# Scaled batched matrix product with a shared weight plus an addend

A Trainium2 kernel in Tile, and a series of changes to it. Each change is traced through the code, then its result is given.

The kernel computes scale * (x @ weight) + add_value over 64 row tiles of 128 rows, with K = 1024 and N = 768. The sync queue walks `STREAM`, loading x into 16 slots of `xs`, loading the weight and the addends into 32 slots of `ao`, and storing finished tiles from the same `ao` slots. ScalarE and Pool copy x as bf16 into two `va` buffers, VectorE transposes these as fp32 pairs into `xt`, and TensorE multiplies `xt` by `w_bf`, the bf16 cast of the weight, into four PSUM buffers of `mm`. VectorE then scales each pair of products and adds the addend in place in `ao`; Pool stores two tiles of the first sixteen itself. The order between engines inside the critical section comes from hand-written semaphores: `x_sem`, `a_sem`, `w_sem`, `by_act`, `by_pool`, `turned`, `casts`, `done`, `made`, `o_sem` and `aside_sem`.

## The reference

~~~python
import numpy as np
def setup_inputs():
    batch, m, k, n = 16, 512, 1024, 768
    return {
        "x": np.random.randn(batch, m, k).astype(np.float32),
        "weight": np.random.randn(k, n).astype(np.float32),
        "scale": np.float32(0.1),
        "add_value": np.random.randn(batch, m, n).astype(np.float32),
    }
def reference(x: np.ndarray, weight: np.ndarray, scale: float,
              add_value: np.ndarray) -> np.ndarray:
    return (scale * np.matmul(x, weight) + add_value).astype(np.float32)
import numpy as _np_drawn
_drawn = setup_inputs
def setup_inputs():
    _np_drawn.random.seed(67363958)
    return _drawn()
~~~

## The kernel

This version passes the check below.

~~~python
import dataclasses
from contextlib import ExitStack
import concourse.bass as bass
import concourse.tile as tile
from concourse import mybir
from concourse._compat import with_exitstack
P = 128
G = 8
R = 16
X_SLOTS = 16
A_SLOTS = 32
CUT = 512
MM_BUFS = 4
XT_TILES = 4
VA_BUFS = 2
MOVE = 4
AHEAD = 4
HALF_BLOCK, PAST, SYNC_AT = 64, 4, 4
STREAM = [
    ("w", 0, 4), ("w", 4, 4), ("a", 0, 8),
    ("x", 8, 8), ("a", 8, 8), ("x", 16, 8), ("a", 16, 16), ("x", 24, 8),
    ("x", 32, 8), ("a+", 16, 16), ("o", 0, 8), ("o", 9, 6), ("a", 32, 8), ("x", 40, 8),
    ("a", 40, 8), ("x", 48, 8), ("o", 16, 8), ("o", 24, 8), ("a", 48, 8), ("x", 56, 4),
    ("x", 60, 4), ("a", 56, 8), ("o", 32, 16), ("o", 48, 12),
    ("o", 60, 4),
]
FIRST, ENDING = (0, 8), 48
PAIR, TURN_AT = slice(8, 16, 7), 2
BY_POOL = [(122, 6), (0, 98), (98, 24)]
@with_exitstack
def kernel_body(
    ctx: ExitStack,
    tc: tile.TileContext,
    x: bass.AP,
    weight: bass.AP,
    scale: float,
    add_value: bass.AP,
    out: bass.AP,
):
    nc = tc.nc
    bf16 = mybir.dt.bfloat16
    fp32 = mybir.dt.float32
    x_f = x.flatten_outer_dims()
    add_f = add_value.flatten_outer_dims()
    out_f = out.flatten_outer_dims()
    M, K = x_f.shape
    _, N = weight.shape
    T = M // P
    KC = K // (2 * P)
    KJ = 2 * KC
    x_v = x_f.rearrange("(g p t) k -> p g t k", p=P, t=R)
    add_v = add_f.rearrange("(g p t) n -> p g t n", p=P, t=R)
    out_v = out_f.rearrange("(g p t) n -> p g t n", p=P, t=R)
    w_v = weight.rearrange("(c p r) n -> p c (r n)", p=P, r=2)
    def rows(view, s, n):
        assert s // R == (s + n - 1) // R
        return view[:, s // R, s % R:s % R + n, :]
    psum = ctx.enter_context(
        tc.tile_pool(name="psum", bufs=1, space=bass.MemoryType.PSUM))
    xs = nc.alloc_sbuf_tensor("xs", [P, X_SLOTS, K], fp32).ap()
    const = ctx.enter_context(tc.tile_pool(name="const", bufs=1))
    ao = const.tile([P, A_SLOTS, N], fp32, name="ao")
    w_bf = const.tile([P, KJ, N], bf16, name="w_bf")
    va = [const.tile([P, MOVE * KC, 4, 64], bf16, name=f"va{i}") for i in range(VA_BUFS)]
    xt = const.tile([P, XT_TILES, KC, P], fp32, name="xt")
    mm = psum.tile([P, MM_BUFS, 1024], fp32, name="mm")
    end_sem = nc.alloc_semaphore("ending")
    w_sem = [tc.alloc_semaphore(f"w{i}") for i in range(2)]
    x_sem = [tc.alloc_semaphore(f"x{i}") for i in range(X_SLOTS // MOVE)]
    a_sem = tc.alloc_semaphore("a")
    o_sem = [tc.alloc_semaphore(f"o{i}") for i in range(2)]
    aside_sem = tc.alloc_semaphore("aside")
    by_act, by_pool, pool_go, turned, casts, done, made = (
        tc.alloc_semaphore(name)
        for name in ("by_act", "by_pool", "pool_go", "turned", "casts", "done", "made"))
    TURNED = MOVE * VA_BUFS
    MADE = TURNED + 2 + MM_BUFS - 2
    W_AT = A_SLOTS - KJ
    def slot(t):
        return t % A_SLOTS
    def store_pair(eng, p, n):
        assert PAIR.stop <= R and PAIR.stop <= A_SLOTS
        eng.dma_start(out_v[p:p + n, 0, PAIR, :], ao[p:p + n, PAIR, :]).then_inc(aside_sem, 16)
    def sync_engine(eng):
        groups, stores, known = 0, [], {}
        def need(sem, value):
            if known.get(sem, 0) < value:
                eng.wait_ge(sem, value)
                known[sem] = value
        for at, (op, s, n) in enumerate(STREAM):
            if at == SYNC_AT:
                eng.addr_align(HALF_BLOCK, offset=PAST, max_nops=0)
            last = s + n - 1
            if op == "w":
                dst = ao[:, W_AT + s:W_AT + s + n, :].rearrange("p (c r) n -> p c (r n)", r=2)
                move, sem = eng.dma_start(dst, w_v[:, s // 2:(s + n) // 2, :]), w_sem[s // 4]
            elif op == "x":
                k = s % X_SLOTS
                if last >= X_SLOTS:
                    moved = 8 * (last + 1 - X_SLOTS) // MOVE
                    need(by_act, moved)
                    need(by_pool, moved)
                move = eng.dma_start(xs[:, k:k + n, :], rows(x_v, s, n))
                sem = x_sem[k // MOVE]
            elif op == "a":
                if groups:
                    need(a_sem, 16 * groups)
                if last == A_SLOTS - 1:
                    need(casts, KJ)
                if s <= PAIR.start + A_SLOTS <= last:
                    need(aside_sem, 16 * len(BY_POOL))
                if s >= A_SLOTS:
                    i = next(j for j, (a, b) in enumerate(stores) if a <= last - 1 - A_SLOTS < a + b)
                    need(o_sem[i % 2], 16 * (i // 2 + 1))
                move = eng.dma_start(ao[:, slot(s):slot(s) + n, :], rows(add_v, s, n))
                sem = a_sem
                groups += 1
            elif op == "a+":
                need(a_sem, 16 * groups)
                eng.sem_inc(a_sem, 16 * (n // G - 1))
                groups += n // G - 1
                continue
            else:
                i = len(stores)
                if i > 1:
                    need(o_sem[i % 2], 16 * (i // 2))
                need(made, MADE + last + 1)
                move = eng.dma_start(rows(out_v, s, n), ao[:, slot(s):slot(s) + n, :])
                sem = o_sem[i % 2] if s < ENDING else end_sem
                stores.append((s, n))
            move.then_inc(sem, 16)
            if op == "x" and n == 2 * MOVE:
                eng.sem_inc(x_sem[k // MOVE + 1], 16)
    def mover(eng, copy, parity, count, go=None, first=0, turns=T // X_SLOTS):
        if go is None:
            eng.preload_act_table(mybir.ActivationFunctionType.Copy)
        with eng.Fori(16 * (first + 1), 16 * (first + turns) + 1, 16) as i:
            for q in range(X_SLOTS // MOVE):
                eng.wait_ge(x_sem[q], i)
                eng.wait_ge(turned, i + (4 * q - 12) if q < 3 else i)
                if go is not None:
                    eng.sem_inc(go, 1)
                k = MOVE * q
                src = xs[:, k:k + MOVE, :].rearrange("p i (c b k) -> p (i c) b k", b=4, k=64)
                for a in (parity, parity + 2):
                    for b in range(4):
                        copy(va[q % VA_BUFS][32 * b:32 * b + 32, :, a, :],
                             src[32 * a:32 * a + 32, :, b, :]).then_inc(count, 1)
    def vector_engine(eng):
        ao_g = ao.rearrange("p (g t) n -> p g t n", t=G)
        def cast_w(s, n):
            eng.wait_ge(w_sem[s // 4], 16)
            eng.tensor_copy(w_bf[:, s:s + n, :], ao[:, W_AT + s:W_AT + s + n, :]).then_inc(casts, n)
        def turn(move, half, moves=None):
            if half == 0:
                eng.wait_ge(by_act, moves)
                eng.wait_ge(by_pool, moves)
            q = 2 * half * KC
            eng.transpose(
                xt[:, 2 * half:2 * half + 2, :, :].rearrange("p i c m -> p (i c m)"),
                va[move % VA_BUFS][:, q:q + 2 * KC, :, :].bitcast(fp32).rearrange("p c a k -> p (c a k)"),
            ).then_inc(turned, 2)
        def finish(pair, at, products):
            eng.wait_ge(done, products)
            a = ao_g[:, at, 2 * pair:2 * pair + 2, :]
            q = 2 * (pair % 2)
            eng.scalar_tensor_tensor(
                a, mm[:, q:q + 2, 0:N], float(scale), a,
                op0=mybir.AluOpType.mult, op1=mybir.AluOpType.add).then_inc(made, 2)
        def group(i, at, last):
            eng.wait_ge(a_sem, i)
            for p in range(4):
                finish(p, at, i + (4 * p - 12) if p < 3 else i)
                if p < 2 or not last:
                    turn(1 if p < 2 else 0, p % 2, i + 8 if p == 2 else i)
        cast_w(0, 4)
        cast_w(4, 4)
        turn(0, 0, 8)
        turn(0, 1)
        with eng.Fori(16, 2 * T, 16) as i:
            group(i, bass.ds((i // 16 + A_SLOTS // G - 1) % (A_SLOTS // G), 1), False)
        s = slot(T - G) // G
        group(2 * T, slice(s, s + 1), True)
    def product(eng, acc, x_j, w_j, j):
        eng.ldweights(x_j, tile_position=(0, 0))
        for n0, n1 in ((0, CUT), (CUT, N)):
            m = eng.add_instruction(mybir.InstMatmult(
                start_tensor_calc=(j == 0), stop_tensor_calc=(j == KJ - 1),
                tile_size=(P, P), tile_position=(0, 0), ldweights=False,
                name=nc.get_next_instruction_name(), engine=eng.engine,
                ins=[eng.lower_ap(w_j[:, n0:n1]), eng.lower_ap(x_j, for_matmul_weights=True)],
                outs=[eng.lower_ap(acc[:, n0:n1])]))
        return m
    def tensor_engine(eng):
        eng.sem_inc(x_sem[1], 16)
        eng.sem_inc(turned, TURNED)
        eng.sem_inc(made, MADE)
        eng.wait_ge(casts, KJ)
        with eng.Fori(TURNED + 2, TURNED + 2 + T, XT_TILES) as i:
            for q in range(XT_TILES):
                if q % 2 == 0:
                    eng.wait_ge(turned, i + q if q else i)
                    eng.wait_ge(made, i + q if q else i)
                for j in range(KJ):
                    x2 = xt[:, q, j // 2, :].bitcast(bf16).rearrange("p (m r) -> p r m", r=2)
                    m = product(eng, mm[:, q, :], x2[:, j % 2, :], w_bf[:, j, :], j)
                if q % 2:
                    m.then_inc(done, 4)
    for eng in (nc.scalar, nc.vector):
        eng.addr_align(HALF_BLOCK, offset=PAST, max_nops=0)
    s, n = FIRST
    place = dataclasses.replace(xs[:, s:s + n, :], dep_tracking_offset=P * X_SLOTS * K)
    first = nc.sync.dma_start(place, rows(x_v, s, n))
    first.then_inc(x_sem[0], 16)
    tc.no_tile_sem_insts.add(first.ins.name)
    with tc.tile_critical(no_gpsimd_drain=True):
        sync_engine(nc.sync)
        mover(nc.scalar, nc.scalar.copy, 0, by_act)
        mover(nc.gpsimd, nc.gpsimd.tensor_copy, 1, by_pool, pool_go, 0, TURN_AT)
        nc.gpsimd.wait_ge(made, MADE + PAIR.stop)
        for p, n in BY_POOL:
            store_pair(nc.gpsimd, p, n)
        nc.gpsimd.addr_align(HALF_BLOCK, offset=PAST, max_nops=0)
        mover(nc.gpsimd, nc.gpsimd.tensor_copy, 1, by_pool, pool_go, TURN_AT, T // X_SLOTS - TURN_AT)
        vector_engine(nc.vector)
        tensor_engine(nc.tensor)
    ctx.close()
    tc.close()
    tc.compile()
    ending = 16 * sum(op == "o" and s >= ENDING for op, s, n in STREAM)
    nc.sync.wait_ge(end_sem, ending).then_inc(end_sem, -ending)
_INS = ['x', 'weight', 'scale', 'add_value']
_OUTS = [((16, 512, 768), 'float32')]
_NUMBERS = {'scale': 0.10000000149011612}
def kernel(**inputs):
    import numpy as _np
    import concourse.bacc as _bacc
    import concourse.tile as _tile
    from concourse import mybir as _mybir
    from concourse.bass_utils import run_bass_kernel_spmd as _run
    nc = _bacc.Bacc("TRN2", target_bir_lowering=False, num_devices=1)
    arrays, args = {}, []
    for name in _INS:
        if name in _NUMBERS:
            args.append(_NUMBERS[name])
            continue
        a = _np.ascontiguousarray(inputs[name])
        if a.dtype.kind in "iu":
            a = a.astype(_np.int64)
        arrays[f"in_{name}_dram"] = a
        args.append(nc.dram_tensor(f"in_{name}_dram", a.shape, _mybir.dt.from_np(a.dtype), kind="ExternalInput").ap())
    for i, (shape, dtype) in enumerate(_OUTS):
        dt = _mybir.dt.from_np(_np.dtype(dtype))
        args.append(nc.dram_tensor(f"out_{i}_dram", shape, dt, kind="ExternalOutput").ap())
    with _tile.TileContext(nc) as tc:
        kernel_body(tc, *args)
    r = _run(nc, [arrays], core_ids=[0])
    got = tuple(r.results[0][f"out_{i}_dram"] for i in range(len(_OUTS)))
    return got[0]
~~~

## The check

Each version is built for the chip and then run in the instruction-level simulator with its race detector on. The run must end, and the outputs must be finite and agree with the reference within bounds. A version can fail by a data race (a PSUM bank conflict among them), a semaphore race, a deadlock, NaN or inf, wrong values, a read of memory that it has not written, or a refusal by the build. The simulator fills memory that was never written with NaN and refuses most reads of bytes that still belong to an earlier tile. Tile gives a tile its slot at its first write; tiles of one tag take their slots in the order in which the code first writes them, while other ready work may be reordered; a deadlock over slots is found when the kernel is built.

## Change 1, to the kernel above

~~~diff
--- before.py
+++ after.py
@@ -15,17 +15,17 @@
 VA_BUFS = 2
 MOVE = 4
 AHEAD = 4
-HALF_BLOCK, PAST, SYNC_AT = 64, 4, 4
+HALF_BLOCK, PAST, SYNC_AT = 64, 4, 3
 STREAM = [
-    ("w", 0, 4), ("w", 4, 4), ("a", 0, 8),
+    ("w", 0, 8), ("a", 0, 8),
     ("x", 8, 8), ("a", 8, 8), ("x", 16, 8), ("a", 16, 16), ("x", 24, 8),
-    ("x", 32, 8), ("a+", 16, 16), ("o", 0, 8), ("o", 9, 6), ("a", 32, 8), ("x", 40, 8),
-    ("a", 40, 8), ("x", 48, 8), ("o", 16, 8), ("o", 24, 8), ("a", 48, 8), ("x", 56, 4),
+    ("x", 32, 8), ("a+", 16, 16), ("o", 0, 14), ("x", 40, 8), ("a", 32, 8),
+    ("x", 48, 8), ("a", 40, 8), ("o", 16, 8), ("o", 24, 8), ("a", 48, 8), ("x", 56, 4),
     ("x", 60, 4), ("a", 56, 8), ("o", 32, 16), ("o", 48, 12),
     ("o", 60, 4),
 ]
 FIRST, ENDING = (0, 8), 48
-PAIR, TURN_AT = slice(8, 16, 7), 2
+PAIR, TURN_AT = range(14, 16), 2
 BY_POOL = [(122, 6), (0, 98), (98, 24)]
 @with_exitstack
 def kernel_body(
@@ -51,7 +51,7 @@
     x_v = x_f.rearrange("(g p t) k -> p g t k", p=P, t=R)
     add_v = add_f.rearrange("(g p t) n -> p g t n", p=P, t=R)
     out_v = out_f.rearrange("(g p t) n -> p g t n", p=P, t=R)
-    w_v = weight.rearrange("(c p r) n -> p c (r n)", p=P, r=2)
+    w_v = weight.rearrange("(p r) n -> p r n", r=KJ)
     def rows(view, s, n):
         assert s // R == (s + n - 1) // R
         return view[:, s // R, s % R:s % R + n, :]
@@ -61,11 +61,11 @@
     const = ctx.enter_context(tc.tile_pool(name="const", bufs=1))
     ao = const.tile([P, A_SLOTS, N], fp32, name="ao")
     w_bf = const.tile([P, KJ, N], bf16, name="w_bf")
-    va = [const.tile([P, MOVE * KC, 4, 64], bf16, name=f"va{i}") for i in range(VA_BUFS)]
+    va = [const.tile([P, MOVE, 4, 2 * P], bf16, name=f"va{i}") for i in range(VA_BUFS)]
     xt = const.tile([P, XT_TILES, KC, P], fp32, name="xt")
     mm = psum.tile([P, MM_BUFS, 1024], fp32, name="mm")
     end_sem = nc.alloc_semaphore("ending")
-    w_sem = [tc.alloc_semaphore(f"w{i}") for i in range(2)]
+    w_sem = tc.alloc_semaphore("w")
     x_sem = [tc.alloc_semaphore(f"x{i}") for i in range(X_SLOTS // MOVE)]
     a_sem = tc.alloc_semaphore("a")
     o_sem = [tc.alloc_semaphore(f"o{i}") for i in range(2)]
@@ -80,7 +80,7 @@
         return t % A_SLOTS
     def store_pair(eng, p, n):
         assert PAIR.stop <= R and PAIR.stop <= A_SLOTS
-        eng.dma_start(out_v[p:p + n, 0, PAIR, :], ao[p:p + n, PAIR, :]).then_inc(aside_sem, 16)
+        eng.dma_start(out_v[p:p + n, 0, PAIR.start:PAIR.stop, :], ao[p:p + n, PAIR.start:PAIR.stop, :]).then_inc(aside_sem, 16)
     def sync_engine(eng):
         groups, stores, known = 0, [], {}
         def need(sem, value):
@@ -92,8 +92,7 @@
                 eng.addr_align(HALF_BLOCK, offset=PAST, max_nops=0)
             last = s + n - 1
             if op == "w":
-                dst = ao[:, W_AT + s:W_AT + s + n, :].rearrange("p (c r) n -> p c (r n)", r=2)
-                move, sem = eng.dma_start(dst, w_v[:, s // 2:(s + n) // 2, :]), w_sem[s // 4]
+                move, sem = eng.dma_start(ao[:, W_AT + s:W_AT + s + n, :], w_v[:, s:s + n, :]), w_sem
             elif op == "x":
                 k = s % X_SLOTS
                 if last >= X_SLOTS:
@@ -110,7 +109,8 @@
                 if s <= PAIR.start + A_SLOTS <= last:
                     need(aside_sem, 16 * len(BY_POOL))
                 if s >= A_SLOTS:
-                    i = next(j for j, (a, b) in enumerate(stores) if a <= last - 1 - A_SLOTS < a + b)
+                    t = max(t for t in range(s - A_SLOTS, last + 1 - A_SLOTS) if t not in PAIR)
+                    i = next(j for j, (a, b) in enumerate(stores) if a <= t < a + b)
                     need(o_sem[i % 2], 16 * (i // 2 + 1))
                 move = eng.dma_start(ao[:, slot(s):slot(s) + n, :], rows(add_v, s, n))
                 sem = a_sem
@@ -141,7 +141,7 @@
                 if go is not None:
                     eng.sem_inc(go, 1)
                 k = MOVE * q
-                src = xs[:, k:k + MOVE, :].rearrange("p i (c b k) -> p (i c) b k", b=4, k=64)
+                src = xs[:, k:k + MOVE, :].rearrange("p i (b k) -> p i b k", b=4)
                 for a in (parity, parity + 2):
                     for b in range(4):
                         copy(va[q % VA_BUFS][32 * b:32 * b + 32, :, a, :],
@@ -149,16 +149,16 @@
     def vector_engine(eng):
         ao_g = ao.rearrange("p (g t) n -> p g t n", t=G)
         def cast_w(s, n):
-            eng.wait_ge(w_sem[s // 4], 16)
+            eng.wait_ge(w_sem, 16)
             eng.tensor_copy(w_bf[:, s:s + n, :], ao[:, W_AT + s:W_AT + s + n, :]).then_inc(casts, n)
         def turn(move, half, moves=None):
             if half == 0:
                 eng.wait_ge(by_act, moves)
                 eng.wait_ge(by_pool, moves)
-            q = 2 * half * KC
+            i = slice(2 * half, 2 * half + 2)
             eng.transpose(
-                xt[:, 2 * half:2 * half + 2, :, :].rearrange("p i c m -> p (i c m)"),
-                va[move % VA_BUFS][:, q:q + 2 * KC, :, :].bitcast(fp32).rearrange("p c a k -> p (c a k)"),
+                xt[:, i, :, :].rearrange("p i c (a m) -> p i c a m", a=4),
+                va[move % VA_BUFS][:, i, :, :].bitcast(fp32).rearrange("p i a (k c) -> p i c a k", c=KC),
             ).then_inc(turned, 2)
         def finish(pair, at, products):
             eng.wait_ge(done, products)
~~~

This change regroups the contraction so partition p holds eight consecutive weight rows, with va, the copies and the transpose re-strided to match, and reorders STREAM with tiles 14 and 15 stored by Pool. Two things are to be checked: whether turn puts into xt the x columns that w_bf[:, j] multiplies, and whether each reload of an ao slot waits through o_sem or aside_sem for that slot's store.

`w_v` is now `weight.rearrange("(p r) n -> p r n", r=KJ)`, so partition p of `w_bf[:, j]` holds weight row 8p + j. The copies put x row 32a + p', column 256b + e, at partition 32b + p' of `va`, index a, element e. `turn` views fp32 pairs as `"p i a (k c) -> p i c a k"`, so block (i, c, a) is 32 partitions by the 32 pairs 4k + c. The Trainium skill, "VectorE: DVE Perf Modes", says the transpose works per 32×32 block. Partition p = 32b + k of `xt` receives columns 256b + 8k + 2c + r. `tensor_engine` takes c = `j // 2` and r = `j % 2`: column 8p + j, matching the weight.

Reload 32–39 has t = 7, in store 0, and waits `o_sem[0]` ≥ 16. Reload 40–47 has t = 13, also store 0, and contains 46, so it waits `aside_sem` ≥ 48: `BY_POOL` parts of 6, 98 and 24 partitions, all 128. Reload 48–55 waits `o_sem[1]` ≥ 16 for store 1; reload 56–63 waits `o_sem[0]` ≥ 32 for store 2. Each slot's store precedes its reload.

Verdict: it passes the check.

Result: the version passed the check.

## Change 2, to the kernel above

This one passes the check and is taken as given; a later change starts from it.

~~~diff
--- before.py
+++ after.py
@@ -15,9 +15,9 @@
 VA_BUFS = 2
 MOVE = 4
 AHEAD = 4
-HALF_BLOCK, PAST, SYNC_AT = 64, 4, 4
+HALF_BLOCK, PAST, SYNC_AT = 64, 4, 2
 STREAM = [
-    ("w", 0, 4), ("w", 4, 4), ("a", 0, 8),
+    ("a", 0, 8),
     ("x", 8, 8), ("a", 8, 8), ("x", 16, 8), ("a", 16, 16), ("x", 24, 8),
     ("x", 32, 8), ("a+", 16, 16), ("o", 0, 8), ("o", 9, 6), ("a", 32, 8), ("x", 40, 8),
     ("a", 40, 8), ("x", 48, 8), ("o", 16, 8), ("o", 24, 8), ("a", 48, 8), ("x", 56, 4),
@@ -81,6 +81,10 @@
     def store_pair(eng, p, n):
         assert PAIR.stop <= R and PAIR.stop <= A_SLOTS
         eng.dma_start(out_v[p:p + n, 0, PAIR, :], ao[p:p + n, PAIR, :]).then_inc(aside_sem, 16)
+    def load_weight(eng):
+        for s in (0, 4):
+            dst = ao[:, W_AT + s:W_AT + s + 4, :].rearrange("p (c r) n -> p c (r n)", r=2)
+            eng.dma_start(dst, w_v[:, s // 2:s // 2 + 2, :], single_packet=True).then_inc(w_sem[s // 4], 16)
     def sync_engine(eng):
         groups, stores, known = 0, [], {}
         def need(sem, value):
@@ -216,6 +220,8 @@
     with tc.tile_critical(no_gpsimd_drain=True):
         sync_engine(nc.sync)
         mover(nc.scalar, nc.scalar.copy, 0, by_act)
+        nc.gpsimd.wait_ge(x_sem[0], 16)
+        load_weight(nc.gpsimd)
         mover(nc.gpsimd, nc.gpsimd.tensor_copy, 1, by_pool, pool_go, 0, TURN_AT)
         nc.gpsimd.wait_ge(made, MADE + PAIR.stop)
         for p, n in BY_POOL:
~~~

## Change 3, to the kernel above

~~~diff
--- before.py
+++ after.py
@@ -150,7 +150,7 @@
         ao_g = ao.rearrange("p (g t) n -> p g t n", t=G)
         def cast_w(s, n):
             eng.wait_ge(w_sem[s // 4], 16)
-            eng.tensor_copy(w_bf[:, s:s + n, :], ao[:, W_AT + s:W_AT + s + n, :]).then_inc(casts, n)
+            eng.tensor_copy(w_bf[:, s:s + n, :], ao[:, s:s + n, :]).then_inc(casts, n)
         def turn(move, half, moves=None):
             if half == 0:
                 eng.wait_ge(by_act, moves)
~~~

This change makes cast_w read the weight from ao slots s to s+n instead of slots W_AT+s to W_AT+s+n. Two things are to be checked: whether the slots that cast_w reads are those the weight loads fill before raising w_sem, and whether every other load into those slots is ordered against the cast.

`W_AT` is `A_SLOTS - KJ` = 32 - 8 = 24. The two `"w"` entries of `STREAM` write `ao` slots 24 to 27 and 28 to 31 and raise `w_sem[0]` and `w_sem[1]`. `cast_w(0, 4)` waits for `w_sem[0]` ≥ 16 and now reads slots 0 to 3; `cast_w(4, 4)` reads 4 to 7. No weight load writes any of these.

Slots 0 to 7 are first written by `("a", 0, 8)`, which raises `a_sem`. VectorE waits on `a_sem` only in `group`, after both casts, so nothing orders that load before the cast. It is the third `STREAM` entry. The Trainium skill, "DMA: Bandwidth & Descriptors", says each engine consumes a ring's descriptors in order. When `w_sem[0]` fills, the engine that raised it last still has its share of the second weight load, 1.5 MiB in all, ahead of the addends. `cast_w(0, 4)` therefore reads parts of those `ao` slots that nothing has written.

A second fault lies behind it: once landed, those slots hold addends, so `w_bf` would be wrong anyway. The unwritten read is met first, at the first cast.

Verdict: it reads memory that it has not written, or goes out of bounds.

Result: the version read memory that it had not written, or went out of bounds.

~~~text
RuntimeError: Attempt to read data for sbuf tensor ao_61 (id: 7) accessed memory that's uninitialized
~~~

## Change 4, on top of change 2

This one passes the check and is taken as given; later changes start from it.

~~~diff
--- before.py
+++ after.py
@@ -95,10 +95,7 @@
             if at == SYNC_AT:
                 eng.addr_align(HALF_BLOCK, offset=PAST, max_nops=0)
             last = s + n - 1
-            if op == "w":
-                dst = ao[:, W_AT + s:W_AT + s + n, :].rearrange("p (c r) n -> p c (r n)", r=2)
-                move, sem = eng.dma_start(dst, w_v[:, s // 2:(s + n) // 2, :]), w_sem[s // 4]
-            elif op == "x":
+            if op == "x":
                 k = s % X_SLOTS
                 if last >= X_SLOTS:
                     moved = 8 * (last + 1 - X_SLOTS) // MOVE
~~~

## Change 5, on top of change 4

~~~diff
--- before.py
+++ after.py
@@ -217,7 +217,7 @@
     with tc.tile_critical(no_gpsimd_drain=True):
         sync_engine(nc.sync)
         mover(nc.scalar, nc.scalar.copy, 0, by_act)
-        nc.gpsimd.wait_ge(x_sem[0], 16)
+        nc.gpsimd.wait_ge(x_sem[0], 1)
         load_weight(nc.gpsimd)
         mover(nc.gpsimd, nc.gpsimd.tensor_copy, 1, by_pool, pool_go, 0, TURN_AT)
         nc.gpsimd.wait_ge(made, MADE + PAIR.stop)
~~~

This change lowers the value of x_sem[0] that Pool waits for before load_weight from 16 to 1. Two things are to be checked: whether load_weight touches no bytes whose safety rests on the first x load having fully landed, and whether mover still waits for the full 16 on x_sem[0] before it reads xs.

`load_weight` reads `w_v` and writes `ao` slots 24 to 31. `first`, the load behind `x_sem[0]`, writes `xs[:, 0:8, :]`, a separate SBUF tensor. No byte of the weight load rests on the x load having landed. Pool's `mover` starts at `i` = 16 and keeps `eng.wait_ge(x_sem[q], i)` ahead of its copies, so `xs` is still read only after the full 16.

What decides is the lowered wait itself. `first` goes out on the sync queue over 128 partitions and raises `x_sem[0]` by 16. The Trainium skill, "DMA: Bandwidth & Descriptors", says such a transfer runs on 16 engines, each posting +1 after its own share, and that only the full 16 means all data landed. The value 1 is reached when one engine of the sixteen has finished.

`nc.gpsimd.wait_ge(x_sem[0], 1)` can therefore pass in the middle of `first`, with an unknown part of it landed. The race detector counts that as a semaphore race. On a chip no data would be harmed, since the wait only times the weight load.

Verdict: it fails with a semaphore race.

Result: the version failed with a semaphore race.

~~~text
SemaphoreRace: Pool (I-192) waits for semaphore $103 x0 >= 1, which can be met part-way through SP (I-69) (incremented it to 16): on hardware the wait may pass before all of it has landed.
~~~
